# A change to a kernel

A Trainium2 kernel in raw Bass. Each change is traced through the code before it is run; then its result is given, and at the end why.

## The inputs

From the reference program:

~~~python
D_MODEL = 1024
BATCH = 1
SEQ = 256
DEPTH = 2
EPS = 1e-6
D_FF = 2816
MLA_HEADS = 8
MLA_Q_LORA = 256
MLA_KV_LORA = 128
MLA_NOPE = 64
MLA_ROPE = 32
MLA_V = 64
MLA_QK = MLA_NOPE + MLA_ROPE
ROPE_BASE = 10000.0
ATTN_BLOCK = 128
GDN_HEADS = 8
GDN_DK = 64
GDN_DV = 64
GDN_CONV = 4
GDN_CHUNK = 64
GDN_QKV_W = GDN_HEADS * (2 * GDN_DK + GDN_DV)
SG_GROUPS = 8
SG_WIDTH = 2048
SG_CHUNK = 128
AB_WIDTHS = (MLA_Q_LORA, MLA_KV_LORA, MLA_ROPE, GDN_QKV_W, GDN_HEADS * GDN_DV, GDN_HEADS, GDN_HEADS)
IN_AB = sum(AB_WIDTHS)
MIX_AB = MLA_HEADS * MLA_V + GDN_HEADS * GDN_DV
kernel_name = "hybrid_mla_gdn_sgmlp_macaron"
_drawn_inputs = setup_inputs
def setup_inputs(seed: int = 0) -> dict:
    key = jax.random.key(seed)
    ks = jax.random.split(key, 24)
    ne = (DEPTH + 1) // 2
    no = DEPTH // 2
    f32 = jnp.float32
    def nrm(k, shape, fan_in):
        return jax.random.normal(k, shape, f32) * (fan_in ** -0.5)
    def gain(k, shape, sd=0.05):
        return 1.0 + sd * jax.random.normal(k, shape, f32)
    dt = jnp.exp(jax.random.uniform(ks[15], (ne, GDN_HEADS), f32, np.log(0.001), np.log(0.1)))
    return {
        "x": jax.random.normal(ks[0], (BATCH, SEQ, D_MODEL), f32),
        "positions": (jnp.arange(SEQ, dtype=jnp.int32)[None, :]
                      + jax.random.randint(ks[1], (BATCH, 1), 0, 1024, jnp.int32)),
        "norm_w": gain(ks[2], (DEPTH, 3, D_MODEL)),
        "ffn_w_gate": nrm(ks[3], (DEPTH, 2, D_MODEL, D_FF), D_MODEL),
        "ffn_w_up": nrm(ks[4], (DEPTH, 2, D_MODEL, D_FF), D_MODEL),
        "ffn_w_down": nrm(ks[5], (DEPTH, 2, D_FF, D_MODEL), D_FF),
        "ab_w_in": nrm(ks[6], (ne, D_MODEL, IN_AB), D_MODEL),
        "mla_q_norm": gain(ks[7], (ne, MLA_Q_LORA)),
        "mla_w_q_b": nrm(ks[8], (ne, MLA_Q_LORA, MLA_HEADS * MLA_QK), MLA_Q_LORA),
        "mla_kv_norm": gain(ks[9], (ne, MLA_KV_LORA)),
        "mla_w_kv_b": nrm(ks[10], (ne, MLA_KV_LORA, MLA_HEADS * (MLA_NOPE + MLA_V)), MLA_KV_LORA),
        "mla_qk_norm_q": gain(ks[11], (ne, MLA_QK)),
        "mla_qk_norm_k": gain(ks[12], (ne, MLA_QK)),
        "gdn_conv_w": nrm(ks[13], (ne, GDN_CONV, GDN_QKV_W), GDN_CONV),
        "gdn_a_log": jnp.log(jax.random.uniform(ks[14], (ne, GDN_HEADS), f32, 1.0, 16.0)),
        "gdn_dt_bias": jnp.log(jnp.expm1(dt)),
        "gdn_out_norm": gain(ks[16], (ne, GDN_DV)),
        "ab_w_out": nrm(ks[17], (ne, MIX_AB, D_MODEL), MIX_AB),
        "sg_w_in": nrm(ks[18], (no, D_MODEL, 2 * SG_WIDTH), D_MODEL),
        "sg_v_norm": gain(ks[19], (no, SG_WIDTH)),
        "sg_w_s": nrm(ks[20], (no, SG_GROUPS, SG_CHUNK, SG_CHUNK), SG_CHUNK),
        "sg_b_s": gain(ks[21], (no, SG_GROUPS, SG_CHUNK), 0.1),
        "sg_w_out": nrm(ks[22], (no, SG_WIDTH, D_MODEL), SG_WIDTH),
    }
def setup_inputs(seed=0):
    import zlib
    import numpy as np
    out = dict(_drawn_inputs(seed))
    spreads = {}
    factors = {'mla_q_norm': 8.0,
     'mla_kv_norm': 4.805,
     'mla_qk_norm_q': 8.0,
     'mla_qk_norm_k': 8.0,
     'sg_v_norm': 9.916,
     'gdn_out_norm': 7.187,
     'sg_b_s': 3.335}
    for name, (base, spread) in spreads.items():
        noise = np.random.default_rng([zlib.crc32(name.encode()), seed]).standard_normal(out[name].shape)
        drawn = base * np.exp(spread * noise) if base else spread * noise
        out[name] = __import__('jax').numpy.asarray(drawn.astype(out[name].dtype))
    for name, factor in factors.items():
        out[name] = (out[name] * factor).astype(out[name].dtype)
    return out
~~~

## The kernel

This version passes the check below. Parts that the changes do not touch are left out, as marked.

~~~python
import numpy as np
import concourse.bass as bass
from concourse import mybir
from contextlib import ExitStack
P = 128
D_MODEL, SEQ, D_FF = 1024, 256, 2816
NT = SEQ // P
KD = D_MODEL // P
KF = D_FF // P
Q_LORA, KV_LORA, NOPE, ROPE, VDIM = 256, 128, 64, 32, 64
QK = NOPE + ROPE
HALF = ROPE // 2
HEADS = 8
DK = 64
CHUNK = 64
CONV = 4
PAIRS = HEADS // 2
# ... lines 18 to 28 left out
def constants():
# ... lines 30 to 40 left out
    for b in LEVELS:
        up = (q // (2 * b) == i64 // (2 * b)) & ((i64 // b) % 2 == 1) & ((q // b) % 2 == 0)
        down = (q // (2 * b) == i64 // (2 * b)) & ((q // b) % 2 == 1) & ((i64 // b) % 2 == 0)
# ... lines 44 to 48 left out
    at, where = 0, {}
# ... lines 50 to 53 left out
def build_trunk(nc, x, positions, norm_w, w_gate, w_up, w_down, ab_in, q_norm, w_q_b, kv_norm, w_kv_b,
# ... lines 55 to 57 left out
    ALU, ACT, AX = mybir.AluOpType, mybir.ActivationFunctionType, mybir.AxisListType
# ... lines 59 to 79 left out
        for k0 in (0, 4):
# ... lines 81 to 87 left out
        for k0 in (0, 4):
# ... lines 89 to 114 left out
    with ctx:
        def sb(name, shape, dt=f32):
            return ctx.enter_context(nc.sbuf_tensor(name, shape, dt))
        sems = {}
        def S(name):
            if name not in sems:
                sems[name] = ctx.enter_context(nc.semaphore(name))
            return sems[name]
        X = sb("X", [P, NT, D_MODEL])
# ... lines 124 to 130 left out
        with ExitStack() as over:
            hTh = over.enter_context(nc.sbuf_tensor("hTh", [P, KF, SEQ], f32r))
            hTl = over.enter_context(nc.sbuf_tensor("hTl", [P, KF, SEQ], f32r))
# ... lines 134 to 137 left out
        R0 = XT0 + 2 * KD * SEQ
        arena = sb("arena", [P, R0 + 8544])
        def at(off, *dims):
            n = int(np.prod(dims))
            v = arena[:, off:off + n]
            if len(dims) == 2:
                v = v.rearrange("p (a b) -> p a b", b=dims[1])
            if len(dims) == 3:
                v = v.rearrange("p (a b c) -> p a b c", b=dims[1], c=dims[2])
            return v
# ... lines 148 to 160 left out
        normT = param_cols[:, 0:48].rearrange("p (s k) -> p s k", k=KD)
# ... lines 162 to 164 left out
        ident, cumul, ones128 = const("ident"), const("cumul"), const("ones")
        ones64 = ones128[:, 0:64]
        norm_rows, param_rows = arena[0:48, H1:H1 + P], arena[0:N_ROWS - 48, H1 + P:H1 + 2 * P]
        s_buf = at(R0, NT, 512)
        h_buf = at(R0 + 1024, NT, 512)
        gate = at(R0 + 4096, 2, 512)
        prod = at(R0 + 5120, 2, 512)
        r_row = at(R0 + 2400, SEQ)
        r_diag = at(R0 + 2656, NT, P)
        squares = [at(R0, 1024), at(R0 + 1024, 1024)]
        wsT = at(4096, GROUPS, P)
        V = at(R0 + 4096, NT, SGW)
        v_norm_row = at(R0 + 2048, SGW)
        ws_raw = at(0, GROUPS, P)
        xs = at(0, NT, D_MODEL)
        qTm, kTm = at(0, HEADS, SEQ), at(2048, HEADS, SEQ)
        tmp, k_sq = at(4096, 1536), at(0, NT, HEADS * NOPE)
        probs = [at(H1 + 384 * i, 3, P) for i in range(2)]
        qm = at(6400, NT, HEADS * QK)
        kvm = at(7936, NT, HEADS * 128)
        pT = at(9984, 2, 3 * P)
        km = at(R0, NT, HEADS * QK)
        PM = at(R0 + 1536, NT, AW)
        Y = at(R0 + 2400, NT, D_MODEL)
        SZ = at(R0 + 4448, NT, 512)
# ... lines 190 to 203 stand in the diff
        head_ss = tiny(16)
        qk_ss = tiny(2, NT * HEADS)
        pe_ss = tiny(NT)
        k_pe, rope_tmp = tiny(NT, ROPE), tiny(4, NT, HALF)
        q_scale, q_nscale = tiny(NT, HEADS), tiny(NT, HEADS)
        qkn_q, qkn_k, gdn_w = tiny(QK), tiny(QK), tiny(DK)
        cosT, sinT, ang, angk = tiny(NT, HALF), tiny(NT, HALF), tiny(NT, HALF), tiny(NT, HALF)
        pos_f = tiny(NT)
        alog, dtb = tiny(HEADS), tiny(HEADS)
        beta, gdec, gc, egc, begc, ek, sp = [tiny(NT, HEADS) for _ in range(7)]
        eg = tiny(4, PAIRS)
        smax, nbias, row_sum, rden = tiny(2, 3), tiny(2, 2), tiny(NT, HEADS), tiny(NT, HEADS)
        v_ss = tiny(4)
        B = [ctx.enter_context(nc.psum_tensor(f"B{i}", [P, 512], f32)) for i in range(8)]
        def bc(ap, shape):
            return ap.broadcast_to(shape)
        def unit_view(ring, j, kt, width):
            return ring[:, j % SLOTS, 0:kt * width].rearrange("p (k n) -> p k n", n=width)
        X_BANK = [0, 1, 2, 3]
        QUARTERS = [(0, 0), (0, 1), (1, 0), (1, 1)]
        N_LIVE = {"ffn0": 33, "ab": u_ffn[1]}.get(stop_after, N_UNITS)
        FFN_SUB = [0, 2, 3, 5]
        D_BANK = ((6, 7), (4, 5))
        PAIR_BANK = [(6, 7)] + [((0, 1), (2, 3))[c % 2] for c in range(PAIRS_F - 1)]
        N_SMALL = 5
        B_UNIT, Z_UNIT = u_ab + 5, u_ab + 10
# ... lines 230 to 235 stand in the diff
        @block.sync
        def _(sp_):
            def load(dst, src, name):
                sp_.dma_start(dst, src).then_inc(S(name), 16)
            def load_first(i):
                load(unit_view(raw, 0, 8, 256)[:, 2 * i:2 * i + 2, :], units[0][2][0][1][:, 2 * i:2 * i + 2, :],
                     f"first_loaded{i}")
            for n in range(2):
                c = slice(512 * n, 512 * n + 512)
                for t in range(NT):
                    load(X[:, t, c], x[0, t * P:(t + 1) * P, c], f"x_loaded{t}{n}")
# ... lines 247 to 249 left out
            def load_unit(j):
                kt, width, pieces = units[j]
                if j >= SLOTS:
                    sp_.wait_ge(S("lo_ready"), j - SLOTS + 1)
                for c0, src in pieces:
                    dst = unit_view(raw, j, kt, width)[:, :, c0:c0 + src.shape[2]]
                    sp_.dma_start(dst, src).then_inc(S(f"raw_loaded{j % SLOTS}"), 16)
# ... lines 257 to 275 left out
            for q, (t, n) in enumerate(QUARTERS):
                sp_.wait_ge(S("x_updated"), 4 * (n_x - 1) + q + 1)
                sp_.dma_start(out[0, t * P:(t + 1) * P, 512 * n:512 * n + 512], X[:, t, 512 * n:512 * n + 512]
# ... lines 279 to 281 left out
        def _(pool):
            def load(dst, src, name):
                pool.dma_start(dst, src).then_inc(S(name), 16)
# ... lines 285 to 307 left out
            mul(qm.rearrange("p t (h d) -> p (t h) d", d=QK), qm.rearrange("p t (h d) -> p (t h) d", d=QK),
                bc(qkn_q.unsqueeze(1), [P, NT * HEADS, QK])).then_inc(S("q_weighted"), 1)
# ... lines 310 to 314 left out
            for t in range(NT):
                mul(k4[:, t, :, 0:NOPE], kv4[:, t, :, 0:NOPE], bc(k_rs[:, t, :].unsqueeze(2), [P, HEADS, NOPE])
                    ).then_inc(S("k_ready"), 1)
                mul(k4[:, t, :, NOPE:QK], bc(k_pe[:, t:t + 1, :], [P, HEADS, ROPE]),
                    bc(k_rs[:, t, :].unsqueeze(2), [P, HEADS, ROPE])).then_inc(S("k_ready"), 1)
            pool.wait_ge(S("z_out"), 2)
            z4 = SZ.rearrange("p t (h d) -> p (t h) d", d=DK)
            nc.gpsimd.tensor_tensor(z4, z4, bc(gdn_w.unsqueeze(1), [P, NT * HEADS, DK]), ALU.mult
                                    ).then_inc(S("z_weighted"), 1)
# ... lines 324 to 337 left out
        def _(act):
            A = nc.scalar.activation
            def hi(j):
                if j >= N_LIVE:
                    return
                kt, width, _ = units[j]
# ... lines 344 to 369 left out
            def r_spread(s):
                act.wait_ge(S("r_sums"), s + 1)
                A(r_row, B[4][:, 0:SEQ], ACT.Copy).then_inc(S("r_row_ready"), 1)
            def sg_hT_hi(c):
                for bank in range(2):
                    act.wait_ge(S("sgT_sums"), 2 * c + bank + 1)
                    A(hTh[:, 4 * c + 2 * bank:4 * c + 2 * bank + 2, :],
                      B[SG_BANK[c][bank]][:].rearrange("p (b n) -> p b n", n=SEQ), ACT.Copy).then_inc(S("sgT_hi"), 1)
# ... lines 378 to 386 left out
            def ffn(f):
# ... lines 388 to 391 left out
                if f == 0:
                    act.wait_ge(S("param_sums"), 1)
                    A(param_cols[:, 48:N_ROWS], B[3][:, 0:N_ROWS - 48], ACT.Copy).then_inc(S("params_ready"), 1)
# ... lines 395 to 406 left out
            act.dma_start(ident, const_dram[:, 0:P]).then_inc(S("ident_loaded"), 16)
            act.dma_start(norm_rows[:], norm_w.rearrange("l s (k p) -> (l s k) p", p=P)).then_inc(S("norm_loaded"), 16)
            for r0, src in ((0, conv_w[0].rearrange("j (b p) -> (j b) p", p=P)),
                            (48, q_norm[0].rearrange("(b p) -> b p", p=P)),
                            (50, kv_norm), (51, sg_bs[0])):
                act.dma_start(param_rows[r0:r0 + src.shape[0], :], src).then_inc(S("rows_loaded"), 16)
# ... lines 413 to 415 left out
            A(param_cols[:, 0:48], B[7][:, 0:48], ACT.Copy).then_inc(S("norm_ready"), 1)
# ... lines 417 to 435 left out
            for t in range(NT):
                A(PM[:, t, :], B[t][:, 0:AW], ACT.Copy, scale=rstd[:, t:t + 1]).then_inc(S("pm_out"), 1)
            LAT = Q_LORA + KV_LORA
            for t in range(NT):
                for c0, c1, dst in ((0, Q_LORA, c_ss[:, t:t + 1]), (Q_LORA, LAT, c_ss[:, 2 + t:3 + t]),
                                    (LAT, AB_W, pe_ss[:, t:t + 1])):
                    A(tmp[:, 512 * t + c0:512 * t + c1], B[t][:, c0:c1], ACT.Square, scale=rstd[:, t:t + 1],
                      accum_out=dst).then_inc(S("c_squared"), 1)
# ... lines 444 to 456 left out
            def nt_out(i):
                act.wait_ge(S("nt_sums"), i + 1)
                A(QKVn[i // 2][:, :, 256 * (i % 2):256 * (i % 2) + 256],
                  B[5][:].rearrange("p (t c) -> p t c", t=NT), ACT.Copy).then_inc(S("nt_out"), 1)
# ... lines 461 to 474 left out
            for t in range(NT):
                q0, q1 = (B[6], B[7]) if t == 0 else (B[0], B[1])
                A(qm[:, t, 0:512], q0[:], ACT.Copy).then_inc(S("q_out"), 1)
                A(qm[:, t, 512:768], q1[:, 0:256], ACT.Copy).then_inc(S("q_out"), 1)
            for t in range(NT):
                act.wait_ge(*((S("kv_sums"), 1) if t == 0 else (S("unit_done"), B_UNIT + 2)))
                q0, q1 = (B[4], B[5]) if t == 0 else (B[6], B[7])
                A(kvm[:, t, 0:512], q0[:], ACT.Copy).then_inc(S("kv_out"), 1)
                A(kvm[:, t, 512:1024], q1[:], ACT.Copy).then_inc(S("kv_out"), 1)
# ... lines 484 to 487 left out
            A(tmp, qm.rearrange("p t n -> p (t n)"), ACT.Square).then_inc(S("q_squared"), 1)
            act.wait_ge(S("kv_out"), 4)
            A(k_sq.rearrange("p t (h d) -> p (t h) d", d=NOPE),
              kvm.rearrange("p t (h d) -> p (t h) d", d=128)[:, :, 0:NOPE], ACT.Square).then_inc(S("k_squared"), 1)
# ... lines 492 to 505 left out
            for t in range(NT):
                A(SZ[:, t, :], B[t][:], ACT.Silu, scale=rstd[:, t:t + 1]).then_inc(S("z_out"), 1)
# ... lines 508 to 516 left out
            def qkT_out(i):
                act.wait_ge(S("qkT_sums"), i + 1)
                dst, t, g = (qTm, kTm)[i // 4], i // 2 % 2, i % 2
                A(dst[0:QK, 4 * g:4 * g + 4, P * t:P * t + P],
                  B[(4, 6)[i % 2]][0:QK, :].rearrange("p (h n) -> p h n", n=P), ACT.Copy
# ... lines 522 to 532 left out
                  accum_out=row_sum[:, 1, h:h + 1]).then_inc(S("exp_done"), 1)
            act.wait_ge(S("gc_ready"), 1)
            for c in range(2):
                for odd in range(2):
                    r = slice(64 * odd, 64 * odd + 64)
                    src = B[2 + c][r, 32:48].rearrange("p (t q o) -> p t q o", t=NT, o=2)[:, :, :, odd]
                    dst = eg[r].rearrange("p (t c) q -> p t c q", c=2)[:, :, c, :]
                    A(dst, src, ACT.Exp).then_inc(S("eg_ready"), 1)
            A(egc, gc, ACT.Exp).then_inc(S("decay_exps"), 1)
# ... lines 542 to 547 stand in the diff
                  B[i % 2][:].rearrange("p (q n) -> p q n", n=SEQ), ACT.Copy).then_inc(S("dT_out"), 1)
# ... lines 549 to 572 stand in the diff
            if stop_after == "ab":
                return
            ffn(1)
            ffn(2)
            b = u_sg
            hi(b + 2)
            hi(b + 3)
            def gate_out(c):
# ... lines 581 to 585 left out
            for c in range(4):
# ... lines 587 to 595 left out
                for t in range(NT):
                    for g in range(2):
                        A(squares[t][:, CG * g:CG * g + CG], V[:, t, 512 * c + CG * g:512 * c + CG * g + CG],
                          ACT.Square, accum_out=v_ss[:, 2 * t + g:2 * t + g + 1]).then_inc(S("v_squared"), 1)
                hi(b + 2 * c + 4)
                hi(b + 2 * c + 5)
                if c == 0:
                    for n in range(2):
                        act.wait_ge(S("wsT_sums"), n + 1)
                        A(wsT[:, 4 * n:4 * n + 4, :], B[6 + n][:].rearrange("p (g n) -> p g n", n=P), ACT.Copy
# ... lines 606 to 629 left out
        def _(dve):
            TT, TS, STT = nc.vector.tensor_tensor, nc.vector.tensor_scalar, nc.vector.scalar_tensor_tensor
            links = [0]
            def link(ins):
                links[0] += 1
                ins.then_inc(S("dve_chain"), 1)
                dve.wait_ge(S("dve_chain"), links[0])
            def rsqrt(dst, ss, n, inv):
                a, u, y = rs_a[:, 0:n], rs_t[:, 0:n], rs_y[:, 0:n]
                link(TS(u, ss, inv, EPS, ALU.mult, ALU.add))
                TS(a, ss, -0.5 * inv, -0.5 * EPS, ALU.mult, ALU.add).then_inc(S("minus_half"), 1)
                halves[0] += 1
                link(TS(u.bitcast(i32), u.bitcast(i32), 1, None, ALU.logical_shift_right))
                link(TS(y.bitcast(i32), u.bitcast(i32), -1.0, float(0x5F3759DF), ALU.mult, ALU.add))
                dve.wait_ge(S("minus_half"), halves[0])
                for step in range(3):
                    link(TT(u, y, y, ALU.mult))
                    link(TT(u, u, a, ALU.mult))
                    ins = STT(dst if step == 2 else y, u, 1.5, y, ALU.add, ALU.mult)
                    if step < 2:
                        link(ins)
                return ins
            halves = [0]
            def lo(j):
                if j >= N_LIVE:
                    return
                kt, width, _ = units[j]
                dve.wait_ge(S("hi_ready"), j + 1)
                n = kt * width
                TT(wlo[:, j % SLOTS, 0:n], raw[:, j % SLOTS, 0:n], whi[:, j % SLOTS, 0:n].bitcast(f32),
                   ALU.subtract).then_inc(S("lo_ready"), 1)
            def x_lo(xi, k, norm):
                dve.wait_ge(S("xT_hi"), 8 * xi + 2 * (k // 2) + 2)
                STT(xTl[:, k, :], B[X_BANK[k // 2]][:, 256 * (k % 2):256 * (k % 2) + 256],
                    normT[:, norm, k:k + 1], xTh[:, k, :].bitcast(f32),
                    ALU.mult, ALU.subtract).then_inc(S("xT_lo"), 1)
            def row_norm(s):
                dve.wait_ge(S("x_squared"), 4 * s + 4)
                link(TT(sumsq, sumsq4[:, :, 0], sumsq4[:, :, 1], ALU.add))
                rsqrt(rstd, sumsq, 2, 1.0 / D_MODEL).then_inc(S("rstd_ready"), 1)
            def sg_hT_lo(c):
                for bank in range(2):
                    dve.wait_ge(S("sgT_hi"), 2 * c + bank + 1)
                    m = slice(4 * c + 2 * bank, 4 * c + 2 * bank + 2)
                    TT(hTl[:, m, :], B[SG_BANK[c][bank]][:].rearrange("p (b n) -> p b n", n=SEQ), hTh[:, m, :].bitcast(f32),
                       ALU.subtract).then_inc(S("sgT_lo"), 1)
            def scale_gate(f, c):
# ... lines 677 to 679 left out
                TT(gate[:, c % 2, :].rearrange("p (b n) -> p b n", n=SEQ),
                   B[PAIR_BANK[c][0]][:].rearrange("p (b n) -> p b n", n=SEQ),
                   bc(r_row.unsqueeze(1), [P, 2, SEQ]), ALU.mult).then_inc(S("gate_scaled"), 1)
# ... lines 683 to 688 left out
            def prod_lo(f, c):
                n = PAIRS_F * f + c
                dve.wait_ge(S("prod_hi"), n + 1)
                TT(hTl[:, 2 * c:2 * c + 2, :], prod[:, c % 2, :].rearrange("p (b n) -> p b n", n=SEQ),
                   hTh[:, 2 * c:2 * c + 2, :].bitcast(f32), ALU.subtract).then_inc(S("prod_lo"), 1)
            def x_update(s, q, factor):
# ... lines 695 to 697 left out
                STT(xv, B[D_BANK[t][n]][:], factor[t], xv, ALU.mult, ALU.add).then_inc(S("x_updated"), 1)
# ... lines 699 to 707 left out
            def spread_diag(s):
                dve.wait_ge(S("rstd_ready"), s + 1)
                for t in range(NT):
                    TS(r_diag[:, t, :], ident, rstd[:, t:t + 1], None, ALU.mult).then_inc(S("r_diag_ready"), 1)
            def angles():
# ... lines 713 to 729 left out
                TS(cosT, cosT, -2.0, 1.0, ALU.mult, ALU.add).then_inc(S("sines_ready"), 1)
# ... lines 731 to 783 left out
            def scale_channels(i):
# ... lines 785 to 789 left out
                TT(xc[:, i % 2, :, :], B[2 + i % 2][:].rearrange("p (s n) -> p s n", n=SEQ),
                   bc(r_row.unsqueeze(1), [P, 2, SEQ]), ALU.mult).then_inc(S("channels_scaled"), 1)
            def conv(i):
                for s in range(2):
                    dve.wait_ge(S("tap_done"), 2 * i + 2)
                    src = xc[:, i % 2, s, :]
# ... lines 796 to 806 left out
            for k in range(3):
                dve.wait_ge(S("cT_hi"), (2, 2, 3)[k])
                STT(hTl[:, k, :], (B[4][:, 256 * k:256 * k + 256] if k < 2 else B[5][:, 0:256]),
                    (qn_col[:, k:k + 1] if k < 2 else kvn_col), hTh[:, k, :].bitcast(f32),
                    ALU.mult, ALU.subtract).then_inc(S("cT_lo"), 1)
# ... lines 812 to 817 left out
            M = NT * HEADS
# ... lines 819 to 829 left out
            rsqrt(qk_rs, qk_rs, 2 * M, 1.0 / QK).then_inc(S("qk_rms"), 1)
# ... lines 831 to 845 left out
            TT(r2, v[2], v[3], ALU.add).then_inc(S("q_ready"), 1)
# ... lines 847 to 870 left out
            def row_max(h):
# ... lines 872 to 874 left out
                src, m = B[SCORE_BANK[h % 4]][:, 0:384].rearrange("p (b n) -> p b n", n=P), smax[:, h % 2, :]
# ... lines 876 to 894 left out
            for t in range(NT):
                TT(Y[:, t, 0:512].rearrange("p (h d) -> p h d", d=VDIM),
                   B[t][:].rearrange("p (h d) -> p h d", d=VDIM),
                   bc(rden[:, t, :].unsqueeze(2), [P, HEADS, VDIM]), ALU.mult).then_inc(S("y_mla"), 1)
            gf = gdec.rearrange("p t h -> p (t h)")
            TT(gU.rearrange("p (m j) -> p m j", j=64), bc(gf.unsqueeze(2), [P, M, 64]),
               bc(cumul.unsqueeze(1), [P, M, 64]), ALU.mult).then_inc(S("gu_ready"), 1)
            dve.wait_ge(S("gc_sums"), 2)
            gcf, ekf = (a.rearrange("p t h -> p (t h)") for a in (gc, ek))
            for c in range(2):
                r = slice(64 * c, 64 * c + 64)
                link(nc.vector.tensor_copy(gcf[r, :], B[2 + c][r, 0:16]))
                link(TT(ekf[r, :], B[2 + c][r, 16:32], gcf[r, :], ALU.subtract))
            link(TS(ekf, ekf, 0.0, None, ALU.add))
            nc.vector.tensor_copy(rs_a[:, 0:16], gcf).then_inc(S("gc_ready"), 1)
            D3 = Dec.rearrange("p (m j) -> p m j", j=64)
            for t in range(NT):
                for c in range(2):
                    r = slice(64 * c, 64 * c + 64)
                    dve.wait_ge(S("gr_sums"), 2 * t + c + 1)
                    link(TT(D3[r, 8 * t:8 * t + 8, :], B[4 + 2 * t + c][r, :].rearrange("p (h j) -> p h j", j=64),
                            bc(gcf[r, 8 * t:8 * t + 8].unsqueeze(2), [64, 8, 64]), ALU.subtract))
            TS(Dec, Dec, 0.0, None, ALU.max).then_inc(S("dec_diff"), 1)
            dve.wait_ge(S("decay_exps"), 2)
            link(TT(begc, beta, egc, ALU.mult))
            per_head(qd, QKVn[0], egc).then_inc(S("gdn_in"), 1)
            per_head(kbe.rearrange("p (t n) -> p t n", t=NT), QKVn[1], begc).then_inc(S("gdn_in"), 1)
            per_head(kt.rearrange("p (t n) -> p t n", t=NT), QKVn[1], ek).then_inc(S("gdn_in"), 1)
            dve.wait_ge(S("dec_exp"), 1)
            link(TT(D3, D3, bc(const("causal").unsqueeze(1), [P, M, 64]), ALU.mult))
            link(TT(DecB.rearrange("p (m j) -> p m j", j=64), D3,
                    bc(beta.rearrange("p t h -> p (t h)").unsqueeze(2), [P, M, 64]), ALU.mult))
            for n, (dst, decay) in enumerate(((Lm, DecB), (Am, Dec))):
                for odd in range(2):
                    dve.wait_ge(S("gram_sums"), 2 * n + odd + 1)
                    view = [a.rearrange("p (q o j) -> p q o j", o=2, j=64)[:, :, odd, :] for a in (dst, decay)]
                    TT(view[0], B[4 + 2 * n + odd][:].rearrange("p (q j) -> p q j", j=64), view[1], ALU.mult
                       ).then_inc(S("la_ready"), 1)
            dve.wait_ge(S("la_ready"), 2)
            m3 = lambda a: a.rearrange("p (m j) -> p m j", j=64)
            h3 = lambda a, t: a[:, 512 * t:512 * t + 512].rearrange("p (m j) -> p m j", j=64)
            eight = lambda name: bc(const(name).unsqueeze(1), [P, HEADS, 64])
            for t in range(NT):
                link(TT(h3(D, t), h3(Lm, t), eight("first"), ALU.mult))
                TT(h3(D, t), eight("eye64"), h3(D, t), ALU.subtract).then_inc(S("d_ready"), 1)
            for t in range(NT):
# ... lines 941 to 946 stand in the diff
                    if n:
                        dve.wait_ge(S("yt_sums"), 2 * (n - 1) + t + 1)
                    TT(h3(M1, t), B[4 + t][:].rearrange("p (m j) -> p m j", j=64), eight(f"level{level}"), ALU.mult
                       ).then_inc(S("m1_ready"), 1)
                for t in range(NT):
                    m = slice(512 * t, 512 * t + 512)
                    if n < 4:
                        dve.wait_ge(S("y_sums"), 2 * n + t + 1)
# ... lines 955 to 989 stand in the diff
            if stop_after == "ab":
                return
            ffn(1)
            ffn(2)
            b = u_sg
            lo(b + 2)
            lo(b + 3)
            for c in range(4):
                lo(b + 2 * c + 4)
                dve.wait_ge(S("v_squared"), 4 * c + 4)
                link(rsqrt(v_ss, v_ss, 4, 1.0 / CG))
                v4 = V[:, :, 512 * c:512 * c + 512].rearrange("p t (g n) -> p t g n", n=CG)
                r4 = v_ss.rearrange("p (t g) -> p t g", g=2).unsqueeze(3)
                TT(v4, v4, bc(r4, [P, NT, 2, CG]), ALU.mult).then_inc(S("v_scaled"), 1)
# ... lines 1004 to 1018 left out
        def _(pe):
            mm, transpose = nc.tensor.matmul, nc.tensor.transpose
            def split_mm(out_ap, lh, ll, rh, rl, first, last):
                mm(out_ap, lh, rh, start=first, stop=False)
                mm(out_ap, lh, rl, start=False, stop=False)
                return mm(out_ap, ll, rh, start=False, stop=last)
            def slot(j):
                kt, width, _ = units[j]
                return unit_view(whi, j, kt, width), unit_view(wlo, j, kt, width)
            def begin(j):
                pe.wait_ge(S("lo_ready"), j + 1)
            def gemm(j, banks, k0, k_all, srcs, xi=None):
                kt, width, _ = units[j]
# ... lines 1032 to 1034 left out
                for k in range(kt):
                    if xi is not None:
                        pe.wait_ge(S("xT_lo"), 8 * xi + max(k0 + k + 1, 4))
                    for t in range(NT):
                        tok = slice(P * t, P * t + P)
# ... lines 1040 to 1044 left out
            def down(stage, base, n_units, done_before=0, upto=None, hidden=None):
                for i in range(done_before, n_units - 2 if upto is None else upto):
                    j = base + i
                    wh, wl = slot(j)
                    begin(j)
                    if hidden is not None:
                        pe.wait_ge(S("prod_lo"), hidden + i + 1)
                    for k in range(2):
                        for t in range(NT):
                            kk, tok = 2 * i + k, slice(P * t, P * t + P)
                            for n in range(2):
                                o, c = B[D_BANK[t][n]][:], slice(512 * n, 512 * n + 512)
                                mm(o, hTh[:, kk, tok], wh[:, k, c], start=kk == 0, stop=False)
                                mm(o, hTh[:, kk, tok], wl[:, k, c], start=False, stop=False)
                            for n in range(2):
                                o, c = B[D_BANK[t][n]][:], slice(512 * n, 512 * n + 512)
                                last = mm(o, hTl[:, kk, tok], wh[:, k, c], start=False, stop=False)
                    last.then_inc(S("unit_done"), 1)
                if upto is not None:
                    return
                for q, (t, n) in enumerate(QUARTERS):
                    tok, c, o = slice(P * t, P * t + P), slice(512 * n, 512 * n + 512), B[D_BANK[t][n]][:]
                    for i in (n_units - 2, n_units - 1):
                        j = base + i
                        wh, wl = slot(j)
                        if q == 0:
                            begin(j)
                            if hidden is not None:
                                pe.wait_ge(S("prod_lo"), hidden + i + 1)
                        for k in range(2):
                            kk = 2 * i + k
                            last = split_mm(o, hTh[:, kk, tok], hTl[:, kk, tok], wh[:, k, c], wl[:, k, c],
                                            False, i == n_units - 1 and k == 1)
                        if q == 3:
                            last.then_inc(S("unit_done"), 1)
                        if i == n_units - 2 and q and stage < 5:
                            x_quarter(stage + 1, q - 1)
                    if q < 3:
                        last.then_inc(S("quarter_done"), 1)
# ... lines 1084 to 1132 left out
            def first_blocks():
# ... lines 1134 to 1144 left out
                transpose(B[5][:, 64:64 + NT], pos_rows[:, 1, :], ident[0:NT, 0:NT]).then_inc(S("pos_sums"), 1)
# ... lines 1146 to 1175 left out
            transpose(B[7][:, 0:48], norm_rows[:], ident[0:48, 0:48]).then_inc(S("norm_sums"), 1)
# ... lines 1177 to 1217 left out
            for k in range(3):
                for t in range(NT):
                    dst = B[4][:, 256 * k + P * t:256 * k + P * t + P] if k < 2 else B[5][:, P * t:P * t + P]
# ... lines 1221 to 1228 left out
            for t in range(NT):
                if t:
                    pe.wait_ge(S("c_squared"), 6)
                for n, (c0, c1) in enumerate(((0, 512), (512, 768))):
                    for k in range(2):
                        tok = slice(P * t, P * t + P)
# ... lines 1235 to 1239 left out
            for t in range(NT):
                pe.wait_ge(*((S("q_out"), 2) if t else (S("nt_out"), 1)))
                for n in range(2):
                    tok, c0 = slice(P * t, P * t + P), 512 * n
# ... lines 1244 to 1259 left out
            for i in range(8):
                src, t, g = (qm, km)[i // 4], i // 2 % 2, i % 2
# ... lines 1262 to 1286 left out
            def weighted_values(h):
# ... lines 1288 to 1290 left out
                e = slice(VDIM * h, VDIM * h + VDIM)
                for t, i, tk, a, z in ((0, 0, 0, True, True), (1, 1, 1, True, False), (1, 2, 0, False, True)):
                    last = mm(B[t][:, e], pT[:, h % 2, P * i:P * i + P], kv_v[:, tk, h, :], start=a, stop=z)
# ... lines 1294 to 1296 left out
            for h in range(HEADS):
# ... lines 1298 to 1302 left out
                for i in range(3):
                    last = transpose(B[4 + h % 2][:, P * i:P * i + P], probs[h % 2][:, i, :], ident)
# ... lines 1305 to 1310 left out
            HC = [slice(0, 64), slice(64, 128)]
            pe.wait_ge(S("g_ready"), 1)
            pe.wait_ge(S("exp_done"), 2 * HEADS)
            for c in range(2):
                r = HC[c]
                g2 = gdec.rearrange("p t h -> p (t h)")
                mm(B[2 + c][r, 0:16], cumul[r, :], g2[r, :], start=True, stop=True)
                mm(B[2 + c][r, 16:32], ones64[r, :], g2[r, :], start=True, stop=True)
                for r2 in HC:
                    last = mm(B[2 + c][r2, 32:48], ones64[r, :], g2[r, :], start=True, stop=True)
                last.then_inc(S("gc_sums"), 1)
            pe.wait_ge(S("gu_ready"), 1)
            for t in range(NT):
                for c in range(2):
                    if t == 0 and c == 0:
                        pe.wait_ge(S("pT_out"), HEADS)
# ... lines 1327 to 1332 stand in the diff
                for g in range(2):
                    n = 2 * i + g
                    if n >= 2:
                        pe.wait_ge(S("dT_out"), n - 1)
                    for q in range(2):
                        for t in range(NT):
# ... lines 1339 to 1344 stand in the diff
                for odd in range(2):
                    r = HC[odd]
                    for t in range(NT):
                        for q in range(PAIRS):
                            for c in range(2):
                                tok = slice(P * t + 64 * c, P * t + 64 * c + 64)
                                col = 64 * (PAIRS * t + q)
                                last = mm(B[4 + 2 * n + odd][HC[c], col:col + 64], left[r, q, tok],
                                          kT[r, q, tok], start=True, stop=True)
                    last.then_inc(S("gram_sums"), 1)
            pe.wait_ge(S("dT_out"), 6)
            eye = const("eye64")
            def problems(t, bank, lhs, rhs):
                for h in range(HEADS):
                    m = slice(64 * (8 * t + h), 64 * (8 * t + h) + 64)
                    for c in range(2):
# ... lines 1361 to 1372 stand in the diff
                        pe.wait_ge(S("d_merged"), 2 * (n - 1) + t + 1)
                    else:
                        pe.wait_ge(S("lt_ready"), t + 1)
                        pe.wait_ge(S("d_ready"), t + 1)
                    problems(t, 4 + t, LT, D).then_inc(S("m1_sums"), 1)
                for t in range(NT):
                    pe.wait_ge(S("m1_ready"), 2 * n + t + 1)
                    if n:
# ... lines 1381 to 1390 stand in the diff
                    for c, odd in ((0, 0), (1, 1), (0, 1), (1, 0)):
                        h = 2 * q + odd
                        last = mm(B[4 + 2 * t + c][HC[odd], 64 * q:64 * q + 64],
# ... lines 1394 to 1440 stand in the diff
            ffn(2)
            b = u_sg
            def gates(c):
                pe.wait_ge(S("v_ready"), c + 1)
                if c:
                    pe.wait_ge(S("gate_ready"), 4 * c)
                else:
                    pe.wait_ge(S("wsT_ready"), 2)
                for t in range(NT):
                    for g in (2 * c, 2 * c + 1):
                        last = mm(B[6 + t][:, CG * (g % 2):CG * (g % 2) + CG], wsT[:, g, :],
                                  V[:, t, CG * g:CG * g + CG], start=True, stop=True)
                    last.then_inc(S("gate_sums"), 1)
            for c in range(8):
                for u in range(2):
# ... lines 1456 to 1459 left out
                    gemm(b + 2 * c + u, (2 * (c % 2), 2 * (c % 2) + 1), 4 * u, KD, XS, 4 if c == 0 else None)
                if c == 0:
                    pe.wait_ge(S("ws_masked"), 1)
                    for g in range(GROUPS):
                        last = transpose(B[6 + g // 4][:, P * (g % 4):P * (g % 4) + P], ws_raw[:, g, :], ident)
# ... lines 1465 to 1474 left out
            down(4, b + 16, 8, upto=2)
            pe.wait_ge(S("y_ready"), 4)
            sg_h_transposes(3)
            down(4, b + 16, 8, done_before=2, upto=6)
            pe.wait_ge(S("sgT_lo"), 8)
            down(4, b + 16, 8, done_before=6)
# ... lines 1481 to 1498 left out
~~~

## The check

Each version is built for the chip and then run in the instruction-level simulator with its race detector on. The run must end, and the outputs must be finite and agree with the reference within bounds. A version can fail by a data race, a semaphore race, a deadlock, NaN or inf, wrong values, a read of memory that it has not written, or a refusal by the build. The simulator fills memory that was never written with NaN and refuses most reads of bytes that still belong to an earlier tile.

## Change 1, to the kernel above

~~~diff
--- before.py
+++ after.py
@@ -190,14 +190,15 @@
         QKVn = [at(R0 + 5472 + 1024 * i, NT, 512) for i in range(3)]
         yc = at(2048, 2, 2, SEQ)
         xc = at(R0 + 2912, 2, 2, SEQ)
-        (gU, Dec, DecB, Lm, Am, LT, AT) = [at(1024 * i, 1024) for i in range(7)]
+        gU, Dec, DecB, Lm, Am = [at(1024 * i, 1024) for i in range(5)]
+        LT, AT = at(R0 + 5472, 1024), at(R0 + 6496, 1024)
         kbe, kt = at(9216, 1024), at(10240, 1024)
         D, DT, M1 = at(7168, 1024), at(8192, 1024), at(2048, 1024)
         kT, qT, qdT, wT = [at(XT0 + 1024 * i, PAIRS, SEQ) for i in range(4)]
         qd = at(R0, NT, 512)
-        state = at(R0 + 1024, PAIRS, P)
-        v_new = at(3072, 512)
-        s_dec = at(3584, PAIRS, P)
+        state = at(R0 + 1024, PAIRS, 64)
+        v_new = at(3072, PAIRS, 2, 64)
+        s_dec = at(3584, PAIRS, 64)
         sumsq4, sumsq, rstd, half_rstd = tiny(NT, 2), tiny(2), tiny(2), tiny(2)
         rs_a, rs_t, rs_y = tiny(32), tiny(32), tiny(32)
         c_ss, c_rs = tiny(4), tiny(4)
@@ -230,6 +231,8 @@
         C_UNIT = [u_ab + i for i in (2, 3, 4, 7, 8, 9)]
         STAGE_END = [u_ab, u_ffn[1], u_ffn[2], u_sg, u_ffn[3], N_UNITS]
         R_OF = {0: 0, 1: 1, 2: 2, 3: 3, 5: 4}
+        YT_BANK = [2, 3, 0, 1]
+        O_BANK = ((5, 6), (2, 3))
         SCORE_BANK = (6, 7, 2, 3)
         SG_BANK = [(4, 5), (4, 5), (4, 5), (0, 1)]
         block = ctx.enter_context(nc.Block())
@@ -542,6 +545,11 @@
             A(ek, ek, ACT.Exp).then_inc(S("decay_exps"), 1)
             act.wait_ge(S("dec_diff"), 1)
             A(Dec, Dec, ACT.Exp, scale=-1.0).then_inc(S("dec_exp"), 1)
+            def yT_hi(k0, k1):
+                for k in range(k0, k1):
+                    act.wait_ge(S("yT_sums"), k // 2 + 1)
+                    A(hTh[:, k, :], B[YT_BANK[k // 2]][:, 256 * (k % 2):256 * (k % 2) + 256], ACT.Copy
+                      ).then_inc(S("yT_hi"), 1)
             for i in range(6):
                 act.wait_ge(S("dT_sums"), i + 1)
                 A((qT, kT, qdT)[i // 2][:, 2 * (i % 2):2 * (i % 2) + 2, :],
@@ -549,24 +557,29 @@
             for n, (dst, name) in enumerate(((LT, "lt_ready"), (AT, "at_ready"))):
                 for t in range(NT):
                     act.wait_ge(S("la_sums"), 2 * n + t + 1)
-                    A(dst[:, 512 * t:512 * t + 512], B[2 * n + t][:], ACT.Copy).then_inc(S(name), 1)
+                    A(dst[:, 512 * t:512 * t + 512], B[6 * n + t][:], ACT.Copy).then_inc(S(name), 1)
+            yT_hi(0, 4)
             for t in range(NT):
                 act.wait_ge(S("w_sums"), t + 1)
                 for c in range(2):
                     A(wT[:, :, P * t + 64 * c:P * t + 64 * c + 64],
                       B[4 + 2 * t + c][:, 0:256].rearrange("p (q n) -> p q n", n=64), ACT.Copy, scale=-1.0
                       ).then_inc(S("w_ready"), 1)
+            def o_squares(t):
+                act.wait_ge(S("o_sums"), 2 * t + 2)
+                for odd in range(2):
+                    A(Dec.rearrange("p (t q o e) -> p t q o e", t=NT, o=2, e=64)[:, t, :, odd, :],
+                      B[O_BANK[t][odd]][:, 0:256].rearrange("p (q e) -> p q e", e=64), ACT.Square
+                      ).then_inc(S("o_squared"), 1)
             for n in range(4):
                 t, c = n // 2, n % 2
                 r = slice(64 * c, 64 * c + 64)
                 act.wait_ge(S("v_sums"), n + 1)
-                A(v_new[r, :], B[0][r, :], ACT.Copy).then_inc(S("v_new_ready"), 1)
-                act.wait_ge(S("o_sums"), n + 1)
-                A(Y[r, t, 512:1024], B[1][r, :], ACT.Copy).then_inc(S("o_out"), 1)
-            for k in range(KD):
-                act.wait_ge(S("yT_sums"), k // 2 + 1)
-                A(hTh[:, k, :], B[X_BANK[k // 2]][:, 256 * (k % 2):256 * (k % 2) + 256], ACT.Copy
-                  ).then_inc(S("yT_hi"), 1)
+                A(v_new[r, :, 0, :], B[0][r, 256 * t:256 * t + 256].rearrange("p (q e) -> p q e", e=64), ACT.Copy
+                  ).then_inc(S("v_new_even"), 1)
+                if n >= 2:
+                    o_squares(n - 2)
+            yT_hi(4, 8)
             for j in range(16, 18):
                 hi(b + j)
             next_x(2)
@@ -941,6 +954,11 @@
                 dve.wait_ge(S("lt_ready"), t + 1)
                 link(TT(h3(DT, t), h3(LT, t), eight("level1"), ALU.mult))
                 TT(h3(DT, t), eight("eye64"), h3(DT, t), ALU.subtract).then_inc(S("dt_ready"), 1)
+            def yT_lo(k0, k1):
+                for k in range(k0, k1):
+                    dve.wait_ge(S("yT_hi"), 2 * (k // 2) + 2)
+                    TT(hTl[:, k, :], B[YT_BANK[k // 2]][:, 256 * (k % 2):256 * (k % 2) + 256],
+                       hTh[:, k, :].bitcast(f32), ALU.subtract).then_inc(S("yT_lo"), 1)
             for n, level in enumerate(LEVELS[1:]):
                 for t in range(NT):
                     dve.wait_ge(S("m1_sums"), 2 * n + t + 1)
@@ -955,35 +973,44 @@
                         TT(D[:, m], D[:, m], B[6 + t][:], ALU.subtract).then_inc(S("d_merged"), 1)
                     dve.wait_ge(S("yt_sums"), 2 * n + t + 1)
                     TT(DT[:, m], DT[:, m], B[t][:], ALU.subtract).then_inc(S("dt_merged"), 1)
-            link(nc.vector.memset(state, 0.0))
-            nc.vector.memset(v_new, 0.0).then_inc(S("state_zero"), 1)
-            for n in range(3):
+                if n == 0:
+                    yT_lo(0, 4)
+            Y4 = Y[:, :, 512:1024].rearrange("p t (q o e) -> p t q o e", o=2, e=64)
+            SZ4 = SZ.rearrange("p t (q o e) -> p t q o e", o=2, e=64)
+            def o_weighted(t):
+                dve.wait_ge(S("o_sums"), 2 * t + 2)
                 for odd in range(2):
-                    r, e = slice(64 * odd, 64 * odd + 64), slice(64 * odd, 64 * odd + 64)
-                    decay = bc(eg[r, n, :].unsqueeze(2), [64, PAIRS, 64])
-                    TT(s_dec[r, :, e], state[r, :, e], decay, ALU.mult).then_inc(S("state_decayed"), 1)
+                    dve.wait_ge(S("o_squared"), 2 * t + odd + 1)
+                    TT(Y4[:, t, :, odd, :], B[O_BANK[t][odd]][:, 0:256].rearrange("p (q e) -> p q e", e=64),
+                       SZ4[:, t, :, odd, :], ALU.mult).then_inc(S("o_weighted"), 1)
+                link(nc.vector.tensor_reduce(head_ss[:, 8 * t:8 * t + 8], h3(Dec, t), AX.X, ALU.add))
+            dve.wait_ge(S("z_weighted"), 1)
+            for n in range(4):
+                t, c = n // 2, n % 2
+                r = slice(64 * c, 64 * c + 64)
+                dve.wait_ge(S("v_sums"), n + 1)
+                nc.vector.tensor_copy(v_new[r, :, 1, :], B[1][r, 256 * t:256 * t + 256].rearrange(
+                    "p (q e) -> p q e", e=64)).then_inc(S("v_new_odd"), 1)
+                if n == 3:
+                    break
+                if n:
+                    dve.wait_ge(S("state_ready"), n)
+                    link(TT(s_dec, state, bc(eg[:, n, :].unsqueeze(2), [P, PAIRS, 64]), ALU.mult))
                 dve.wait_ge(S("s_sums"), n + 1)
-                dve.wait_ge(S("state_decayed"), 2 * n + 2)
-                for odd in range(2):
-                    r, e = slice(64 * odd, 64 * odd + 64), slice(64 * odd, 64 * odd + 64)
-                    TT(state[r, :, e], s_dec[r, :, e],
-                       B[2][r, :].rearrange("p (q e) -> p q e", e=P)[:, :, e], ALU.add
-                       ).then_inc(S("state_ready"), 1)
-                dve.wait_ge(S("state_ready"), 2 * n + 2)
-            dve.wait_ge(S("o_out"), 4)
+                new = B[4][:, 0:256].rearrange("p (q e) -> p q e", e=64)
+                if n:
+                    TT(state, s_dec, new, ALU.add).then_inc(S("state_ready"), 1)
+                else:
+                    nc.vector.tensor_copy(state, new).then_inc(S("state_ready"), 1)
+            o_weighted(0)
+            o_weighted(1)
+            link(rsqrt(head_ss, head_ss, M, 1.0 / DK))
             O4 = Y[:, :, 512:1024].rearrange("p t (h d) -> p t h d", d=DK)
-            d4 = Dec.rearrange("p (t h d) -> p t h d", t=NT, d=DK)
-            link(TT(d4, O4, O4, ALU.mult))
-            link(nc.vector.tensor_reduce(head_ss, m3(Dec), AX.X, ALU.add))
-            link(rsqrt(head_ss, head_ss, M, 1.0 / DK))
             hs = head_ss.rearrange("p (t h) -> p t h", t=NT).unsqueeze(3)
-            link(TT(O4, O4, bc(hs, [P, NT, HEADS, DK]), ALU.mult))
-            dve.wait_ge(S("z_weighted"), 1)
-            TT(Y[:, :, 512:1024], Y[:, :, 512:1024], SZ, ALU.mult).then_inc(S("y_gdn"), 1)
-            for k in range(KD):
-                dve.wait_ge(S("yT_hi"), 2 * (k // 2) + 2)
-                TT(hTl[:, k, :], B[X_BANK[k // 2]][:, 256 * (k % 2):256 * (k % 2) + 256],
-                   hTh[:, k, :].bitcast(f32), ALU.subtract).then_inc(S("yT_lo"), 1)
+            dve.wait_ge(S("o_weighted"), 4)
+            for t in range(NT):
+                TT(O4[:, t], O4[:, t], bc(hs[:, t], [P, HEADS, DK]), ALU.mult).then_inc(S("y_gdn"), 1)
+            yT_lo(4, 8)
             for j in range(16, 18):
                 lo(b + j)
             next_x(2, [1.0, 1.0])
@@ -1327,6 +1354,13 @@
                     mm(B[4 + 2 * t + c][HC[c], :], ones64[HC[c], :], gU[HC[c], 512 * t:512 * t + 512],
                        start=True, stop=True).then_inc(S("gr_sums"), 1)
             pe.wait_ge(S("y_mla"), 2)
+            def y_transposes(k0, k1):
+                for t in range(NT):
+                    for k in range(k0, k1):
+                        last = transpose(B[YT_BANK[k // 2]][:, 256 * (k % 2) + P * t:256 * (k % 2) + P * t + P],
+                                         Y[:, t, P * k:P * k + P], ident)
+                        if t == NT - 1 and k % 2:
+                            last.then_inc(S("yT_sums"), 1)
             for i, src in enumerate((QKVn[0], QKVn[1], qd)):
                 if i == 2:
                     pe.wait_ge(S("gdn_in"), 1)
@@ -1339,6 +1373,10 @@
                             last = transpose(B[n % 2][:, 256 * q + P * t:256 * q + P * t + P],
                                              src[:, t, P * (2 * g + q):P * (2 * g + q) + P], ident)
                     last.then_inc(S("dT_sums"), 1)
+                if i == 1:
+                    pe.wait_ge(S("eg_ready"), 4)
+                    pe.wait_ge(S("gc_ready"), 1)
+                    y_transposes(0, 4)
             pe.wait_ge(S("dT_out"), 4)
             pe.wait_ge(S("dec_diff"), 1)
             for n, left in enumerate((kT, qT)):
@@ -1361,12 +1399,10 @@
                         last = mm(B[bank][HC[c], 64 * h:64 * h + 64], lhs[HC[c], m],
                                   (eye[HC[c], :] if rhs is None else rhs[HC[c], m]), start=True, stop=True)
                 return last
-            pe.wait_ge(S("eg_ready"), 4)
-            pe.wait_ge(S("gc_ready"), 1)
             for n, src in enumerate((Lm, Am)):
                 pe.wait_ge(S("la_ready"), 2 * n + 2)
                 for t in range(NT):
-                    problems(t, 2 * n + t, src, None).then_inc(S("la_sums"), 1)
+                    problems(t, 6 * n + t, src, None).then_inc(S("la_sums"), 1)
             for n in range(5):
                 for t in range(NT):
                     if n:
@@ -1381,10 +1417,10 @@
                         pe.wait_ge(S("dt_merged"), 2 * (n - 1) + t + 1)
                     else:
                         pe.wait_ge(S("dt_ready"), t + 1)
+                        pe.wait_ge(S("at_ready"), t + 1)
                     if n < 4:
                         problems(t, 6 + t, DT, M1).then_inc(S("y_sums"), 1)
                     problems(t, t, M1, DT).then_inc(S("yt_sums"), 1)
-            pe.wait_ge(S("at_ready"), 2)
             for t in range(NT):
                 pe.wait_ge(S("dt_merged"), 9 + t)
                 for q in range(PAIRS):
@@ -1394,47 +1430,52 @@
                                   kbe[HC[c], 512 * t + 64 * h:512 * t + 64 * h + 64],
                                   DT[HC[c], 64 * (8 * t + h):64 * (8 * t + h) + 64], start=True, stop=True)
                 last.then_inc(S("w_sums"), 1)
+            def heads(): return [(q, odd, 2 * q + odd) for q in range(PAIRS) for odd in range(2)]
+            for t in range(NT):
+                for q, odd, h in heads():
+                    m = slice(64 * (8 * t + h), 64 * (8 * t + h) + 64)
+                    for r in HC:
+                        last = mm(B[odd][r, 64 * (4 * t + q):64 * (4 * t + q) + 64], DT[r, m],
+                                  QKVn[2][r, t, 64 * h:64 * h + 64], start=(t == 0 and q == 0), stop=True,
+                                  skip_group_check=True)
+            last.then_inc(S("v_sums"), 1)
             pe.wait_ge(S("w_ready"), 4)
-            pe.wait_ge(S("state_zero"), 1)
+            pe.wait_ge(S("yT_lo"), 4)
             for n in range(4):
                 t, c = n // 2, n % 2
                 r, tok = HC[c], slice(P * t + 64 * c, P * t + 64 * c + 64)
                 if n:
-                    pe.wait_ge(S("v_new_ready"), n)
-                for h in range(HEADS):
-                    last = mm(B[0][r, 64 * h:64 * h + 64], DT[r, 64 * (8 * t + h):64 * (8 * t + h) + 64],
-                       QKVn[2][r, t, 64 * h:64 * h + 64], start=h == 0, stop=n == 0, skip_group_check=True)
+                    pe.wait_ge(S("state_ready"), n)
+                    for q, odd, h in heads():
+                        last = mm(B[odd][r, 64 * (4 * t + q):64 * (4 * t + q) + 64], wT[HC[odd], q, tok],
+                                  state[HC[odd], q, :], start=False, stop=True, skip_group_check=True)
+                    last.then_inc(S("v_sums"), 1)
+                    for q, odd, h in heads():
+                        last = mm(B[O_BANK[t][odd]][r, 64 * q:64 * q + 64], qdT[HC[odd], q, tok],
+                                  state[HC[odd], q, :], start=q == 0, stop=False,
+                                  skip_group_check=True)
+                    last.then_inc(S("qs_sums"), 1)
+                pe.wait_ge(S("v_new_even"), n + 1)
+                pe.wait_ge(S("v_new_odd"), n + 1)
+                if n < 3:
+                    for q, odd, h in heads():
+                        last = mm(B[4][HC[odd], 64 * q:64 * q + 64], kt[r, 512 * t + 64 * h:512 * t + 64 * h + 64],
+                                  v_new[r, q, odd, :], start=q == 0, stop=True, skip_group_check=True)
+                    last.then_inc(S("s_sums"), 1)
                 if n:
-                    pe.wait_ge(S("state_ready"), 2 * n)
-                    pe.wait_ge(S("o_out"), n)
-                    for q in range(PAIRS):
-                        last = mm(B[0][r, P * q:P * q + P], wT[:, q, tok], state[:, q, :], start=False, stop=True,
-                                  skip_group_check=True)
-                last.then_inc(S("v_sums"), 1)
-                for q in range(PAIRS):
-                    if n:
-                        mm(B[1][r, P * q:P * q + P], qdT[:, q, tok], state[:, q, :], start=q == 0, stop=False,
-                           skip_group_check=True)
-                pe.wait_ge(S("v_new_ready"), n + 1)
-                for h in range(HEADS):
-                    last = mm(B[1][r, 64 * h:64 * h + 64], AT[r, 64 * (8 * t + h):64 * (8 * t + h) + 64],
-                              v_new[r, 64 * h:64 * h + 64], start=(n == 0 and h == 0), stop=True,
-                              skip_group_check=True)
+                    pe.wait_ge(S("qs_sums"), n)
+                for q, odd, h in heads():
+                    last = mm(B[O_BANK[t][odd]][r, 64 * q:64 * q + 64],
+                              AT[r, 64 * (8 * t + h):64 * (8 * t + h) + 64], v_new[r, q, odd, :],
+                              start=(n == 0 and q == 0), stop=True, skip_group_check=True)
                 last.then_inc(S("o_sums"), 1)
-                if n < 3:
-                    for q in range(PAIRS):
-                        last = mm(B[2][:, P * q:P * q + P], kt[r, 512 * t + P * q:512 * t + P * q + P],
-                                  v_new[r, P * q:P * q + P], start=True, stop=True)
-                    last.then_inc(S("s_sums"), 1)
-            pe.wait_ge(S("y_gdn"), 1)
-            for t in range(NT):
-                for k in range(KD):
-                    last = transpose(B[X_BANK[k // 2]][:, 256 * (k % 2) + P * t:256 * (k % 2) + P * t + P],
-                                     Y[:, t, P * k:P * k + P], ident)
-                    if t == NT - 1 and k % 2:
-                        last.then_inc(S("yT_sums"), 1)
+            pe.wait_ge(S("o_weighted"), 2)
+            down(1, b + 12, 4, upto=1)
+            pe.wait_ge(S("y_gdn"), 2)
+            y_transposes(4, 8)
+            down(1, b + 12, 4, done_before=1, upto=2)
             pe.wait_ge(S("yT_lo"), 8)
-            down(1, b + 12, 4)
+            down(1, b + 12, 4, done_before=2)
             if stop_after == "ab":
                 return
             ffn(1)
~~~

### Trace

1. Hunks in order.
 - Layout: LT and AT move to R0+5472 and R0+6496; state and s_dec shrink to 256 columns; v_new becomes [PAIRS, 2, 64].
 - New YT_BANK = [2,3,0,1] and O_BANK = ((5,6),(2,3)).
 - ACT: yT_hi is split 0..3 and 4..7; the AT copy reads B[6+t]; v_new_even, o_squares into Dec.
 - DVE: yT_lo is split; v_new_odd; a packed state chain from B[4]; o_weighted; two y_gdn increments.
 - PE: early y_transposes(0,4); Am problems go to banks 6,7; a bulk U product in banks 0,1; wT, qdT and AT products with a bank per `odd`, kt products in bank 4; down(1) in three parts.

2. LT and AT now lie on QKVn[0] (R0+5472..6496) and QKVn[1] (R0+6496..7520). Could a reader of q or k remain? The readers in the printed lines are the dT transposes (PE) and the three `per_head` calls (DVE). ACT writes LT after la_sums 1. PE reaches that after `la_ready` 2, which DVE raises behind the per_head calls and chained `link`s, and after dT_out 6. AT waits la_sums 3. QKVn[2] starts at R0+7520 and is untouched. Closed.

3. Why the move? Some of the lines between hTh/hTl and the arena are left out. The sizes suggest an overlay: 2·22·256 = 11264, exactly where kt ends. Under it hTh[0:4] is arena 0..1024 (gU), hTh[4:8] is 1024..2048 (Dec), hTl[0:4] is 5632..6656 and hTl[4:8] is 6656..7680.
 - gU: last read by the gr_sums matmuls, before la_sums. Closed.
 - hTl[0:4]: the old LT/AT range, now vacated; D starts at 7168.
 - hTl[4:8] touches D up to 7680. D is last read in level n=4, long before yT_lo(4,8).
 - hTh[4:8] on Dec: ACT writes after yT_sums 3, which needs y_gdn 2, after the linked reduces of Dec.
 All close.

4. Early transposes, banks 2,3. They held gc sums, read by ACT (eg) and DVE (gcf, ekf). `pe.wait_ge(S("eg_ready"), 4)` and gc_ready 1 now stand before y_transposes(0,4). Y[:, :, 0:512] is covered by y_mla 2. Deadlock? ACT raises all eg increments before its dT loop and needs only gc_ready, from DVE. Closed.

5. Am in banks 6,7. The gram results there are read under `la_ready` 4, and the PE loop waits 2·1+2 = 4. The next writer is `problems(t, 6 + t, DT, M1)`, behind the new at_ready t+1. Bank t is rewritten by `problems(t, t, M1, DT)` after lt_ready t+1. Banks 2,3 stay with yT until yT_lo 4, which PE awaits before the recurrence. DVE calls yT_lo(0,4) after level 0; ACT's yT_hi(0,4) needs la_sums 4, issued before any level. No cycle.

6. Bulk U. Banks 0,1 were read for dt_merged; the w loop waits 9 and 10. For each odd and r the first matmul (t=0, q=0) starts. The Trainium skill states that `first_mm` clears the bank only in the quadrants written, so the start for HC[1] leaves HC[0] bits set. Later columns find clear bits and overwrite. Column 64·(4·1+3)+64 = 512 fits. The wT additions with start=False then accumulate.

7. Recurrence trips.
 - n=0: v_sums 1; ACT copies B[0][0:64, 0:256] to v_new[.., 0, ..] and DVE copies B[1] to v_new[.., 1, ..]: both halves written before PE reads. kt products go to B[4], free since w_ready 4. Both odd values write HC[odd], so DVE reads all 128 partitions of 256 written columns. state = new, correct for a zero start. AT starts banks 5,6 in HC[0].
 - n=1: state_ready 1; wT is added in HC[1], v_sums 2; qdT starts HC[1] of banks 5,6, leaving HC[0]. AT adds after qs_sums 1; o_sums 2. DVE forms s_dec with eg[:, 1, :], awaits s_sums 2, updates state. PE's reads of the old state precede s_sums 2.
 - n=2: columns 256:512, HC[0], banks 2,3, state_ready 2.
 - n=3: state_ready 3 exists because DVE breaks only at n==3; no s product. v_sums ends at 4, as both readers expect.

8. Row tiles: could two row tiles meet in one bank × quadrant, which the Trainium skill's PSUM page calls a collision? wT and qdT use row tile HC[odd], and each odd has its own bank. AT uses row tile r in those same O banks and quadrants; `pe.wait_ge(S("qs_sums"), n)` separates them. wT after bulk U is separated by v_sums 1 and the state chain. kt uses row tile r in bank 4 for both column halves; the next n waits for state_ready. Bulk U writes both halves of a bank from two row tiles, but in different quadrants, where the page's measured collision is per quadrant. Closed.

9. Memory reuse. v_new (3072..3584) and s_dec (3584..3840) lie on Lm, last read for la_sums and D. Row r of v_new at n=2 is overwritten after v_sums 3, behind PE's n=0 reads. Dec as square buffer: its last decay read is la_ready 4, before at_ready, which precedes v_sums. state at R0+1024 lies outside qd (R0..R0+1024). Closed.

10. Engine pairs on PSUM. ACT reads B[0] and DVE B[1]. DVE reads O_BANK[t][odd] after o_squared 2t+odd+1, so ACT has left that bank. In the yT_lo calls DVE waits `yT_hi` 2·(k//2)+2, both halves of the bank.

11. Norm math. Squares land at head 2q+odd in Dec, and the reduce gives head_ss[:, 8t:8t+8]. Y = O·SZ, then times rsqrt: the same product reordered. z_weighted is awaited first, o_weighted 4 before the in-place scaling. O4[:, t] and hs[:, t] are [P, 8, 64] and [P, 8, 1]. Each of these DVE operations takes at most one PSUM input, and its SBUF inputs start at partition 0.

12. Down in parts. Could down write banks still read? Unit 0 uses 6,7,4,5. Banks 5,6: o_weighted 2, itself behind the squares of t=0. Bank 4: state_ready 3. Bank 7: w_ready 4. It reads kk 0,1 (yT_lo 4). y_transposes(4,8) use banks 0,1, free after v_new_even/odd 4; the increments give yT_sums 3,4. Unit 1 reads kk 2,3. The last call has range(2,2) empty, then units 2,3 by quarter after yT_lo 8. Each unit increments unit_done once, as before. Any begin(j) wait needs lo of b+12..b+15; the DVE lines from the recurrence to lo(b+16) hold no lo call, so those came earlier and cannot block.

13. Weighing: nothing stayed open. The riskiest access is the mix of qdT and AT products from different row tiles in the O banks, closed by `pe.wait_ge(S("qs_sums"), n)`. The next riskiest is yT_lo(0,4) writing hTl early, closed by moving LT and AT. The left-out arena lines keep some doubt; the forecast is a pass.

Verdict before the run: it passes the check (chance of passing: 88 in 100).

### Result

The version passed the check. It also gave the right result on a Trainium2 chip.

## Why change 1 passed

A near version failed with a data race:

~~~text
PsumBankConflict: PSUM bank conflict (core 0): Activation READ(B2) and the earlier PE WRITE(B2) both use PSUM bank 2, partitions 0-31, and nothing orders them: the earlier instruction is PE instruction #2676 and engine Activation is only synchronized with PE instructions through #2669.
Prior Instruction I-6246 :  PE Matmult out=[dt.float32@B2_set+448:[[512, 64], [1, 64]]] in=[dt.float32@arena_set+16576:[[23904, 64], [1, 64]], dt.float32@arena_set+14208:[[23904, 64], [1, 64]]] start_tensor_calc=False stop_tensor_calc=False tile_size=(64, 64) tile_position=(0, 0) 
[cut]
~~~

From that version to this one:

~~~diff
--- before.py
+++ after.py
@@ -233,4 +233,5 @@
         R_OF = {0: 0, 1: 1, 2: 2, 3: 3, 5: 4}
         YT_BANK = [2, 3, 0, 1]
+        O_BANK = ((5, 6), (2, 3))
         SCORE_BANK = (6, 7, 2, 3)
         SG_BANK = [(4, 5), (4, 5), (4, 5), (0, 1)]
@@ -569,5 +570,5 @@
                 for odd in range(2):
                     A(Dec.rearrange("p (t q o e) -> p t q o e", t=NT, o=2, e=64)[:, t, :, odd, :],
-                      B[2 + odd][:, 256 * t:256 * t + 256].rearrange("p (q e) -> p q e", e=64), ACT.Square
+                      B[O_BANK[t][odd]][:, 0:256].rearrange("p (q e) -> p q e", e=64), ACT.Square
                       ).then_inc(S("o_squared"), 1)
             for n in range(4):
@@ -981,5 +982,5 @@
                 for odd in range(2):
                     dve.wait_ge(S("o_squared"), 2 * t + odd + 1)
-                    TT(Y4[:, t, :, odd, :], B[2 + odd][:, 256 * t:256 * t + 256].rearrange("p (q e) -> p q e", e=64),
+                    TT(Y4[:, t, :, odd, :], B[O_BANK[t][odd]][:, 0:256].rearrange("p (q e) -> p q e", e=64),
                        SZ4[:, t, :, odd, :], ALU.mult).then_inc(S("o_weighted"), 1)
                 link(nc.vector.tensor_reduce(head_ss[:, 8 * t:8 * t + 8], h3(Dec, t), AX.X, ALU.add))
@@ -1451,6 +1452,6 @@
                     last.then_inc(S("v_sums"), 1)
                     for q, odd, h in heads():
-                        last = mm(B[2 + odd][r, 64 * (4 * t + q):64 * (4 * t + q) + 64], qdT[HC[odd], q, tok],
-                                  state[HC[odd], q, :], start=(n == 1 and q == 0), stop=False,
+                        last = mm(B[O_BANK[t][odd]][r, 64 * q:64 * q + 64], qdT[HC[odd], q, tok],
+                                  state[HC[odd], q, :], start=q == 0, stop=False,
                                   skip_group_check=True)
                     last.then_inc(S("qs_sums"), 1)
@@ -1465,8 +1466,9 @@
                     pe.wait_ge(S("qs_sums"), n)
                 for q, odd, h in heads():
-                    last = mm(B[2 + odd][r, 64 * (4 * t + q):64 * (4 * t + q) + 64],
+                    last = mm(B[O_BANK[t][odd]][r, 64 * q:64 * q + 64],
                               AT[r, 64 * (8 * t + h):64 * (8 * t + h) + 64], v_new[r, q, odd, :],
                               start=(n == 0 and q == 0), stop=True, skip_group_check=True)
                 last.then_inc(S("o_sums"), 1)
+            pe.wait_ge(S("o_weighted"), 2)
             down(1, b + 12, 4, upto=1)
             pe.wait_ge(S("y_gdn"), 2)
~~~

The weak spot is the squaring pipeline. ACT calls `o_squares(n - 2)` at n=2, so it reads the t=0 outputs while PE already produces those for t=1. ACT holds only v_sums 3 and o_sums 2. PE issues the n=2 qdT matmuls after v_sums 3, and nothing makes them wait for ACT.

The near version kept both t in `B[2 + odd]`, with t=1 at columns 256 to 511. Its message shows that overlap: the PE write at `B2_set+448` is 256 + 64·3, so t=1, q=3, odd=0. Its `stop_tensor_calc=False` and position (0, 0) fit the qdT product at n=2. If #2669 is the last wT matmul, the seventh qdT matmul is #2676. The ACT read is likely `o_squares(0)`. Disjoint columns do not help: the PSUM page makes the rule bank × quadrant.

`O_BANK = ((5, 6), (2, 3))` puts t=0 in banks 5,6, which PE leaves alone during n=2 and n=3. Unit 0 of `down` writes banks 4 to 7, so it needs `pe.wait_ge(S("o_weighted"), 2)`: DVE has then read both t=0 banks, each behind its o_squared. That wait arrived with the bank split; its removal is not run.

The trace in hindsight. The forecast was right. Steps 10 and 12 come nearest to the deciding point: ACT before DVE on each O bank, and o_weighted 2 before `down`. No step sets ACT's squares of t=0 against PE's n=2 writes; step 7 only names "banks 2,3" for n=2. Step 13 ranks the row-tile mix in the O banks as riskiest, while the near version broke on the bank shared by the two t. Step 3 kept a doubt over left-out lines; the pass settles that layout doubt only for the printed version, and the chip result agrees.

To carry over. When a change lets ACT or DVE read one block's PSUM result while PE goes on to the next block, compare bank and 32-partition quadrant rather than columns, and find the wait before PE's next write to that bank.
